# A change to a kernel

A Trainium2 kernel in raw Bass. Each change is traced through the code before it is run; then its result is given, and at the end why.

## The inputs

From the reference program:

~~~python
D_MODEL = 1024
BATCH = 1
SEQ = 512
DEPTH = 1
CHUNK = 64
N_LEFT_CHUNKS = 8
BAND = (N_LEFT_CHUNKS + 1) * CHUNK
HEAD_DIM = 64
N_HEADS_A = 8
N_HEADS_B = 8
WIDTH_A = N_HEADS_A * HEAD_DIM
WIDTH_B = N_HEADS_B * HEAD_DIM
POOL_WINDOWS = (2, 4, 8, 16)
N_POOL_GROUPS = len(POOL_WINDOWS)
POOL_GROUP_DIM = D_MODEL // 8
WIDTH_C = N_POOL_GROUPS * POOL_GROUP_DIM
N_BRANCHES = 3
MAX_REL_DIST = 2 * CHUNK
REL_TABLE = MAX_REL_DIST + CHUNK
D_FF = 2816
CONV_WIDTH = 3
Q_BLOCK = 128
EPS = 1e-6
IN_SIZES = (WIDTH_A, WIDTH_A, WIDTH_A, WIDTH_B, WIDTH_B, WIDTH_B, WIDTH_C,
            N_BRANCHES * D_MODEL)
IN_COLS = sum(IN_SIZES)
IN_SPLITS = [int(v) for v in np.cumsum(IN_SIZES)[:-1]]
kernel_name = "hybrid_chunk_causal_gated_branches"
_drawn_inputs = setup_inputs
def setup_inputs(seed: int = 0) -> dict:
    key = jax.random.key(seed)
    ks = jax.random.split(key, 20)
    f32 = jnp.float32
    n = lambda k, shape, s: jax.random.normal(k, shape, f32) * s
    L = DEPTH
    return {
        "x": n(ks[0], (BATCH, SEQ, D_MODEL), 1.0),
        "norm_mix": 1.0 + n(ks[1], (L, D_MODEL), 0.05),
        "w_in": n(ks[2], (L, D_MODEL, IN_COLS), D_MODEL ** -0.5),
        "b_gate": n(ks[3], (L, N_BRANCHES * D_MODEL), 0.1),
        "q_norm_a": 1.0 + n(ks[4], (L, HEAD_DIM), 0.05),
        "k_norm_a": 1.0 + n(ks[5], (L, HEAD_DIM), 0.05),
        "rel_bias_a": n(ks[6], (L, N_HEADS_A, REL_TABLE), 0.5),
        "w_pool": n(ks[7], (L, N_POOL_GROUPS, POOL_GROUP_DIM, POOL_GROUP_DIM), POOL_GROUP_DIM ** -0.5),
        "pool_scale": 1.0 + n(ks[8], (L, WIDTH_C), 0.1),
        "w_branch_a": n(ks[9], (L, WIDTH_A, D_MODEL), WIDTH_A ** -0.5),
        "w_branch_b": n(ks[10], (L, WIDTH_B, D_MODEL), WIDTH_B ** -0.5),
        "w_branch_c": n(ks[11], (L, WIDTH_C, D_MODEL), WIDTH_C ** -0.5),
        "w_out": n(ks[12], (L, D_MODEL, D_MODEL), D_MODEL ** -0.5),
        "norm_ffn": 1.0 + n(ks[13], (L, D_MODEL), 0.05),
        "w_up": n(ks[14], (L, D_MODEL, 2 * D_FF), D_MODEL ** -0.5),
        "conv_w": n(ks[15], (L, CONV_WIDTH, 2 * D_FF), CONV_WIDTH ** -0.5),
        "conv_b": n(ks[16], (L, 2 * D_FF), 0.02),
        "w_down": n(ks[17], (L, D_FF, D_MODEL), D_FF ** -0.5),
    }
def setup_inputs(seed=0):
    import zlib
    import numpy as np
    out = dict(_drawn_inputs(seed))
    spreads = {}
    factors = {'q_norm_a': 8.0, 'k_norm_a': 8.0, 'conv_b': 4.229}
    for name, (base, spread) in spreads.items():
        noise = np.random.default_rng([zlib.crc32(name.encode()), seed]).standard_normal(out[name].shape)
        drawn = base * np.exp(spread * noise) if base else spread * noise
        out[name] = __import__('jax').numpy.asarray(drawn.astype(out[name].dtype))
    for name, factor in factors.items():
        out[name] = (out[name] * factor).astype(out[name].dtype)
    return out
~~~

## The kernel

This version passes the check below. Parts that the changes do not touch are left out, as marked.

~~~python
import concourse.bass as bass
from concourse import mybir
from contextlib import ExitStack
FP32 = mybir.dt.float32
F32R = mybir.dt.float32r
ACT = mybir.ActivationFunctionType
ALU = mybir.AluOpType
P = 128
S = 512
TT = S // P
D = 1024
KD = D // P
HD = 64
PAIRS = 4
WB = 512
KB = WB // P
FF = 2816
KF = FF // P
# ... lines 19 to 21 left out
MASKED = -1e30
WINDOWS = (2, 4, 8, 16)
GROUPS = (3, 2, 1, 0)
UNIT = KD * P
# ... lines 26 to 28 left out
N_QK0 = 5
N_VB = 6
# ... lines 31 to 40 stand in the diff
PROJ = (0, 1)
HEAD = (5, 2)
# ... lines 43 to 50 left out
def build(nc, x, norm_mix, w_in, b_gate, q_norm_a, k_norm_a, rel_bias_a, w_pool, pool_scale,
          w_branch_a, w_branch_b, w_branch_c, w_out, norm_ffn, w_up, conv_w, conv_b, w_down, out):
    ctx = ExitStack()
    with ctx:
        def sb(name, shape, dt=FP32):
            return ctx.enter_context(nc.sbuf_tensor(name, shape, dt))
        def sem(name):
            return ctx.enter_context(nc.semaphore(name))
        def region(kb, *specs):
            with ExitStack() as scope:
                if kb:
                    scope.enter_context(nc.sbuf_tensor(f"below_{specs[0][0]}", [P, 256 * kb], FP32))
                return [scope.enter_context(nc.sbuf_tensor(n, s, d)) for n, s, d in specs]
        w_raw = sb("w_raw", [P, 2, UNIT])
        w_hi = sb("w_hi", [P, 2, UNIT], F32R)
        w_lo = sb("w_lo", [P, 2, UNIT], F32R)
        h_hi = sb("h_hi", [P, KD, S], F32R)
        h_lo = sb("h_lo", [P, KD, S], F32R)
        ident = sb("ident", [P, P])
# ... lines 70 to 84 left out
        CW0, CW1, BG, GM, GF = (0, 0), (0, 44), (0, 88), (0, 112), (0, 120)
        CW2, CB, PSC, GQ, GK = (1, 0), (1, 44), (1, 88), (1, 92), (1, 93)
        def pcol(where, i):
            t, c = where
            return par[:, t, c + i:c + i + 1] if isinstance(i, int) else par[:, t, bass.ds(i + c, 1)]
# ... lines 90 to 95 left out
        o_hi, o_lo, gates = region(0, ("o_hi", [P, 2 * KB, S], F32R), ("o_lo", [P, 2 * KB, S], F32R),
# ... lines 97 to 110 left out
        u_pad, = region(64, ("u_pad", [P, 4, 16 + S], FP32))
        win, = region(73, ("win", [P, 2, 16 + S], FP32))
        pl_hi, = region(80, ("pl_hi", [P, 2, S], F32R))
# ... lines 114 to 122 stand in the diff
        conv_in, conv_out, sg, r_ffn = region(
            92, ("conv_in", [P, 4, 2 + S], FP32), ("conv_out", [P, 4, S], FP32),
            ("sg", [P, 2, S], FP32), ("r_ffn", [P, S], FP32))
        raw_t, t_sum = region(16, ("raw_t", [P, 2, 2, WB], FP32), ("t_sum", [P, 4, WB], FP32))
        c1, c5, c6, u3 = region(16, ("c1", [P, 2, WB], FP32), ("c5", [P, 2, WB], FP32), ("c6", [P, 2, WB], FP32),
                                ("u3", [P, 2, WB], FP32))
        w_raw2, = region(76, ("w_raw2", [P, 2, UNIT], FP32))
        s13, = region(116, ("s13", [P, 2, S], FP32))
        sq_x1, r_hi, r_lo = region(132, ("sq_x1", [P, D], FP32), ("r_hi", [P, TT, P], F32R), ("r_lo", [P, TT, P], F32R))
# ... lines 132 to 137 stand in the diff
        gmix_landed, gmix_in_psum, gmix_ready = sem("gmix_landed"), sem("gmix_in_psum"), sem("gmix_ready")
# ... lines 139 to 145 stand in the diff
        par_in_psum, par_ready = sem("par_in_psum"), sem("par_ready")
        ssq_done, ln_done, exp0_done, tok_step, rstd_ready = (sem("ssq_done"), sem("ln_done"), sem("exp0_done"),
# ... lines 148 to 171 left out
        u_init, u_stored, win_step, pl_step, pl_ready = (sem("u_init"), sem("u_stored"), sem("win_step"),
                                                         sem("pl_step"), sem("pl_ready"))
        inv_step = sem("inv_step")
        win_ready = sem("win_ready")
        pl_hi_ready, pl_lo_ready, wp_hi_ready, wp_lo_ready = (sem("pl_hi_ready"), sem("pl_lo_ready"),
# ... lines 177 to 183 stand in the diff
            sem("x1_ssq"), sem("x1_ln"), sem("x1_exp"), sem("ffn_step"), sem("diag_ready"), sem("r_in_psum"),
            sem("r_ready"))
        cin_zero, cin_ready, tap_init, tap1_done, conv_done = (sem("cin_zero"), sem("cin_ready"), sem("tap_init"),
                                                    sem("tap1_done"), sem("conv_done"))
        sg_ready, act_ready = sem("sg_ready"), sem("act_ready")
        raw_landed, t_step, t_ready, t_stored = sem("raw_landed"), sem("t_step"), sem("t_ready"), sem("t_stored")
        d_landed = [sem(f"d_landed{i}") for i in range(4)]
# ... lines 191 to 201 left out
        def r32(ap):
            return ap.bitcast(FP32)
        def own(h):
            return slice(HD * h, HD * h + HD)
        def segs():
# ... lines 207 to 212 stand in the diff
        win_v0 = win_c[:, 0:2, V_A * P:V_A * P + WB]
        wa_v, wb_v, wc_v = (w[0].rearrange("(k p) (j c) -> p k j c", p=P, c=P)
                            for w in (w_branch_a, w_branch_b, w_branch_c))
        wo_v = w_out[0].rearrange("(k p) (h c) -> p k h c", p=P, h=2)
# ... lines 217 to 222 stand in the diff
        d_wlo = [w_lo[:, :, :], h_lo[:, 0:4, :].rearrange("p (u k) c -> p u (k c)", u=2)]
        out_v = out[0].rearrange("(t p) (h d) -> p t h d", p=P, h=2)
        @block.sync
        def _(sp):
            def x_load(t, g):
                c = slice(g * WB, g * WB + WB)
                sp.dma_start(x_in[:, t, c], xw[:, t, c]).then_inc(x_landed[t][g], 16)
            def load(n, slot, halves):
                if not (isinstance(n, int) and n < 2):
                    sp.wait_ge(lo_ready, n - 1)
                for i, src in enumerate(halves):
                    k, c = src.shape[1], src.shape[-1]
                    dst = w_raw[:, slot, i * k * c:(i + 1) * k * c].rearrange("p (k c) -> p k c", k=k)
                    sp.dma_start(dst, src).then_inc(w_landed[slot], 16)
# ... lines 237 to 264 left out
            def slot(s, qj, kj):
# ... lines 266 to 279 left out
            sp.wait_ge(negmax_ready, 8 * TT)
            sp.dma_start(wp_raw[:, :, :], w_pool[0].rearrange("g c e -> c g e")).then_inc(wp_landed, 16)
            for i in range(2):
                cols(b + 4 + i, i, win_v, GATE + 14 + i)
            with sp.Fori(0, KD // 2) as mm:
                for i in range(2):
                    m = mm * 2 + i
                    n = mm * 6 + (N_MERGE + 3 * i)
# ... lines 288 to 321 stand in the diff
                pair_load(p + 1)
            up_units(NP - 1)
            sums_store(NP - 1)
            def down_load(m, e, u, first, halves):
                if first and e == 0:
                    sp.wait_ge(lo_ready, N_DOWN - 1 + u)
                elif not first:
                    sp.wait_ge(d_lo, m - 3)
                for i, (dst, src) in enumerate(halves):
                    sp.dma_start(dst, src).then_inc(d_landed[2 * e + u], 16)
# ... lines 332 to 338 stand in the diff
                                                      (unit_half(e, 1, 1), sums_v[:, bass.ds(step, 1), 1, :])])
            def load_y(p, e):
                m = p * 2 + 2 * NP
# ... lines 342 to 363 left out
        def _(pool):
# ... lines 365 to 397 left out
            for i, g in enumerate(GROUPS):
                w = WINDOWS[g]
                pool.wait_ge(u_stored, i + 1)
                src, width, n = u_pad[:, g, :], 1, 0
                if i >= 1:
                    pool.wait_ge(pl_ready, i)
                while width < w:
                    lo = 2 * width - 1
                    dst = win[:, n % 2, :]
                    ins = pool.tensor_tensor(dst[:, lo:16 + S], src[:, lo:16 + S],
                                             src[:, lo - width:16 + S - width], ALU.add)
                    src, width, n = dst, 2 * width, n + 1
                    if width < w:
                        step += 1
# ... lines 412 to 417 stand in the diff
            act = nc.scalar.activation
            def hi(n, slot):
                a.wait_ge(w_landed[slot], ((n // 2 + 1) * 32) if isinstance(n, int) else 0)
                if not (isinstance(n, int) and n < 2):
                    a.wait_ge(unit_done, n - 1)
                act(w_hi[:, slot, :], w_raw[:, slot, :], ACT.Copy).then_inc(hi_ready, 1)
            def hi_at(n, slot, half):
                a.wait_ge(w_landed[slot], half * 32 + 32)
                a.wait_ge(unit_done, n - 1)
                act(w_hi[:, slot, :], w_raw[:, slot, :], ACT.Copy).then_inc(hi_ready, 1)
# ... lines 428 to 669 left out
            hi(b + 7, 1)
# ... lines 671 to 706 stand in the diff
            a.wait_ge(x1_ln, 1)
            act(tok[:, 3, :], tok[:, 2, :], ACT.Exp, scale=-0.5).then_inc(x1_exp, 1)
# ... lines 709 to 711 left out
            act(r_ffn[:, :], ps[:, 4, :], ACT.Copy).then_inc(r_ready, 1)
            def up(jj, first, last=False, step=None):
                for i in range(2):
                    j = jj * 2 + i
                    n = jj * 4 + (N_UP + 2 * i)
                    for gv in range(2):
                        e = 2 * i + gv
                        if last and i == 1:
                            down_hi(gv, 0, gv, 0)
                            if gv == 1:
                                down_hi(2, 1, 0, 0)
                        elif not (first and e in (0, 2)):
                            hi_at(n + gv + 2, gv, jj * 2 + (N_UP // 2 + i + 1))
                        a.wait_ge(cin_ready, jj * 4 + (e + 1))
                        if not first:
                            a.wait_ge(act_ready, jj * 2 + (i - 1))
                        act(conv_out[:, e, :], conv_in[:, e, 2:2 + S], ACT.Identity, scale=pcol(CW2, j + KF * gv),
                            bias=pcol(CB, j + KF * gv)).then_inc(tap_init, 1)
                        if step is not None and e == 1:
                            a_hi_x(step, step)
                    if last and i == 1:
                        down_hi(3, 1, 1, 0)
                    if first and i == 0:
                        hi(N_UP + 4, 0)
# ... lines 736 to 742 stand in the diff
                    a.wait_ge(d_done, m - 3)
                act(d_whi[e][:, u, 0:wide], d_raw[e][:, u, 0:wide], ACT.Copy).then_inc(d_hi, 1)
            def a_hi_x(step, e):
# ... lines 746 to 748 left out
                act(a_hi[:, e, 0:S], act_sb[:, step * 2, :], ACT.Copy).then_inc(a_hi_ready, 1)
                act(a_hi[:, e, S:UNIT], s13[:, e, :], ACT.Copy).then_inc(a_hi_ready, 1)
# ... lines 751 to 767 left out
            up(NP - 1, False, last=True, step=1)
            with a.Fori(0, 4) as kk:
                prepare_x(kk * 2 + 2, 0, kk + 1)
# ... lines 771 to 777 stand in the diff
            act(c5[:, :, :], ps[:, 6:8, :], ACT.Copy).then_inc(c_ready, 1)
            down_hi(2 * NP + 2, 0, 0, 6)
            a.wait_ge(p_done, 2)
            act(c6[:, :, :], ps[:, 0:2, :], ACT.Copy).then_inc(c_ready, 1)
# ... lines 782 to 790 left out
        def _(d):
            v = nc.vector
            def lo(n, slot):
                d.wait_ge(hi_ready, n + 1)
                v.tensor_tensor(w_lo[:, slot, :], w_raw[:, slot, :], r32(w_hi[:, slot, :]), ALU.subtract)\
                    .then_inc(lo_ready, 1)
# ... lines 797 to 1102 left out
            oc_split_lo(0)
            oc_split_lo(1)
# ... lines 1105 to 1171 stand in the diff
            v.tensor_scalar(ms, tok[:, 0, :], -0.5 / D, -0.5 * EPS, ALU.mult, ALU.add).then_inc(ffn_step, 1)
            d.wait_ge(x1_exp, 1)
            d.wait_ge(ffn_step, 1)
            v.tensor_tensor(c, r, r, ALU.mult).then_inc(ffn_step, 1)
            d.wait_ge(ffn_step, 2)
            v.tensor_tensor(c, c, ms, ALU.mult).then_inc(ffn_step, 1)
            d.wait_ge(ffn_step, 3)
            v.scalar_tensor_tensor(out=r1, in0=c, scalar=1.5, in1=r, op0=ALU.add, op1=ALU.mult).then_inc(ffn_step, 1)
# ... lines 1180 to 1209 left out
            def up(jj, last=False, step=None):
                for i in range(2):
                    n = jj * 4 + (N_UP + 2 * i)
                    for gv in range(2):
                        conv_input(jj, i, gv)
                        if last and i == 1:
                            down_lo(gv, 0, gv)
                            if gv == 1:
                                down_lo(2, 1, 0)
                        else:
                            lo(n + gv + 2, gv)
                        taps(jj, i, gv)
                        if gv == 1:
                            gated(jj, i)
# ... lines 1224 to 1232 stand in the diff
                conv_input(0, 0, 0)
                lo(N_UP + 3, 1)
# ... lines 1235 to 1249 left out
            def s_x(step, e):
# ... lines 1251 to 1253 left out
                a11, a21, a22 = act_sb[:, step * 2, 0:HT], act_sb[:, step * 2, HT:S], act_sb[:, step * 2 + 1, HT:S]
# ... lines 1255 to 1265 left out
            def s4(p):
                a21, a12 = act_sb[:, p * 2, HT:S], act_sb[:, p * 2 + 1, 0:HT]
# ... lines 1268 to 1278 left out
            def prepare_y(p, e):
                m = p * 2 + 2 * NP
                s4(p)
                down_lo(m, e, 0)
# ... lines 1283 to 1289 stand in the diff
            down_lo(3, 1, 1)
            with d.Fori(0, 4) as kk:
                prepare_x(kk * 2 + 2, 0)
                prepare_x(kk * 2 + 3, 1)
# ... lines 1294 to 1301 stand in the diff
            d.wait_ge(d_done, 2 * NP)
            d.wait_ge(u_step, 1)
            v.tensor_tensor(u3[:, :, :], ps[:, 2:4, :], c6[:, :, :], ALU.add).then_inc(u_step, 1)
            prepare_y(4, 1)
            d.wait_ge(u_step, 2)
            v.tensor_tensor(rows_of(2, 1), rows_of(2, 1), u3[:, :, :], ALU.add).then_inc(u_step, 1)
# ... lines 1308 to 1327 left out
            for q in range(2):
                o = slice(q * HT, q * HT + HT)
                v.tensor_tensor(out_sb[:, 6, o], ps[:, 1, o], x1[:, 3, o], ALU.add).then_inc(out_ready, 1)
        @block.tensor
        def _(pe):
            mm3 = nc.tensor.matmul
            def product(dst, l_hi, l_lo, r_hi, r_lo, start, stop, **kw):
# ... lines 1335 to 1350 stand in the diff
                    mm3(ps[:, V_A_BANKS[0], :], ones_heads[:, :], h_lo[:, 0, :], start=True, stop=True)
# ... lines 1352 to 1355 left out
            nc.tensor.transpose(ps[:, 0, 0:KD], g_row[:, :], ident[0:KD, 0:KD]).then_inc(gmix_in_psum, 1)
# ... lines 1357 to 1365 left out
            def value_product(bank, k, t, c, slot):
                tk = slice(t * P, t * P + P)
# ... lines 1368 to 1536 left out
            def merge(mm, i, first):
# ... lines 1538 to 1558 left out
                pe.wait_ge(lo_ready, n + 3)
# ... lines 1560 to 1563 left out
                last.then_inc(unit_done, 1)
            merge(0, 0, True)
            merge(0, 1, True)
# ... lines 1567 to 1603 stand in the diff
                pe.wait_ge(diag_ready, 1)
                mm3(ps[:, 4, :], ones_all[:, :], r_lo[:, :, :], start=True, stop=False)
                mm3(ps[:, 4, :], ones_all[:, :], r_hi[:, :, :], start=False, stop=True).then_inc(r_in_psum, 1)
            def up(jj, first):
                for i in range(2):
                    for gv in range(2):
                        e = 2 * i + gv
# ... lines 1611 to 1617 stand in the diff
            def quarter(bank, e, a_at, u, h, start, stop, banks=False):
                c = slice(h * WB, h * WB + WB)
                for i in range(2):
                    tk = slice(a_at * HT + i * P, a_at * HT + i * P + P)
# ... lines 1622 to 1671 left out
def kernel(**inputs):
# ... lines 1673 to 1678 left out
    for name in _INS:
        a = _np.ascontiguousarray(inputs[name])
        arrays[f"in_{name}_dram"] = a
        args.append(nc.dram_tensor(f"in_{name}_dram", a.shape, _mybir.dt.from_np(a.dtype), kind="ExternalInput").ap())
    args.append(nc.dram_tensor("out_0_dram", (1, S, D), _mybir.dt.float32, kind="ExternalOutput").ap())
# ... lines 1684 to 1686 left out
~~~

## The check

Each version is built for the chip and then run in the instruction-level simulator with its race detector on. The run must end, and the outputs must be finite and agree with the reference within bounds. A version can fail by a data race, a semaphore race, a deadlock, NaN or inf, wrong values, a read of memory that it has not written, or a refusal by the build. The simulator fills memory that was never written with NaN and refuses most reads of bytes that still belong to an earlier tile.

## Change 1, to the kernel above

~~~diff
--- before.py
+++ after.py
@@ -31,10 +31,14 @@
 N_SLOT = 10
 N_MERGE = N_SLOT + 4 * 8 + 2
 N_OUT = N_MERGE + 3 * KD
-N_UP = N_OUT + KD
+N_UP = N_OUT
 N_DOWN = N_UP + 2 * KF
 NP = KF // 2
 HT = S // 2
+NO = KD // 2
+MX = 7 * HT
+H2_ORDER = (4, 5, 6, 7, 0, 1, 2, 3)
+H2_BANK = (2, 3, 6, 7, 0, 1, 4, 5)
 S_OFF = (896, 1024, 512, 0)
 T_OFF = (0, 512, 1024, 896)
 SCORES = 1280
@@ -114,9 +118,14 @@
         wp_hi, wp_lo, wp_raw = region(89, ("wp_hi", [P, 4, P], F32R), ("wp_lo", [P, 4, P], F32R),
                                       ("wp_raw", [P, 4, P], FP32))
         pl_lo, pl = region(96, ("pl_lo", [P, 2, S], F32R), ("pl", [P, S], FP32))
-        x_re, m_hi, m_lo, oc_hi, oc_lo = region(
-            64, ("x_re", [P, TT, D], FP32), ("m_hi", [P, KD, S], F32R), ("m_lo", [P, KD, S], F32R),
-            ("oc_hi", [P, KB, S], F32R), ("oc_lo", [P, KB, S], F32R))
+        wraw_o, wsum_o = region(64, ("wraw_o", [P, 2, 2, WB], FP32), ("wsum_o", [P, 4, WB], FP32))
+        mx_hi01, mx_lo01 = region(80, ("mx_hi01", [P, 2, MX], F32R), ("mx_lo01", [P, 2, MX], F32R))
+        mx_hi23, mx_lo23 = region(32, ("mx_hi23", [P, 2, 8 * HT], F32R), ("mx_lo23", [P, 2, 8 * HT], F32R))
+        w_raw2o, = region(108, ("w_raw2o", [P, 2, UNIT], FP32))
+        oc_hi, oc_lo = region(112, ("oc_hi", [P, KB, S], F32R), ("oc_lo", [P, KB, S], F32R))
+        mp, mst = region(128, ("mp", [P, 2, S], FP32), ("mst", [P, 4 * HT], FP32))
+        o1, o5, o7, o_u2 = region(128, ("o1", [P, 2, WB], FP32), ("o5", [P, 2, WB], FP32), ("o7", [P, 2, WB], FP32),
+                                  ("o_u2", [P, 2, WB], FP32))
         mg, = region(136, ("mg", [P, 4, S], FP32))
         x1, = region(0, ("x1", [P, TT, D], FP32))
         act_sb, = region(32, ("act", [P, KF, S], FP32))
@@ -132,6 +141,7 @@
         a_hi, a_lo = region(124, ("a_hi", [P, 2, UNIT], F32R), ("a_lo", [P, 2, UNIT], F32R))
         out_sb, = region(92, ("out_sb", [P, 8, S], FP32))
         ps = ctx.enter_context(nc.psum_tensor("ps", [P, 8, S], FP32))
+        out_sums_dram = nc.dram_tensor("out_sums", (NO, P, 4 * WB), FP32, kind="Internal").ap()
         sums_dram = nc.dram_tensor("down_sums", (NP, P, 4 * WB), FP32, kind="Internal").ap()
         frow_dram = nc.dram_tensor("rel_bias_rows", (8, REL_ROW), FP32, kind="Internal").ap()
         x_landed = [[sem(f"x_landed{t}_{g}") for g in range(2)] for t in range(TT)]
@@ -139,7 +149,12 @@
         rows_landed, rel_landed, bias_landed, frow_stored = (sem("rows_landed"), sem("rel_landed"),
                                                              sem("bias_landed"), sem("frow_stored"))
         wp_landed = sem("wp_landed")
-        xre_landed = sem("xre_landed")
+        x1_landed = sem("x1_landed")
+        ow_hi, ow_lo, ow_done = sem("ow_hi"), sem("ow_lo"), sem("ow_done")
+        mst_step, mst_ready, mx_hi_ready, mx_lo_ready = (sem("mst_step"), sem("mst_ready"), sem("mx_hi_ready"),
+                                                         sem("mx_lo_ready"))
+        op_kept, x1_step = sem("op_kept"), sem("x1_step")
+        set_landed, set_stored = sem("set_landed"), sem("set_stored")
         w_landed = [sem("w_landed0"), sem("w_landed1")]
         hi_ready, lo_ready, unit_done = sem("hi_ready"), sem("lo_ready"), sem("unit_done")
         const_step, const_ready, rows_zero = sem("const_step"), sem("const_ready"), sem("rows_zero")
@@ -177,7 +192,6 @@
                                                               sem("wp_hi_ready"), sem("wp_lo_ready"))
         mix_done, oc_hi_ready, oc_lo_ready = sem("mix_done"), sem("oc_hi_ready"), sem("oc_lo_ready")
         sig_ab, sig_c, mg_step, mg_ready = sem("sig_ab"), sem("sig_c"), sem("mg_step"), sem("mg_ready")
-        m_hi_ready, m_lo_ready = sem("m_hi_ready"), sem("m_lo_ready")
         x1_acc, x1_ready, x1_t_done, h2_hi, h2_lo = (sem("x1_acc"), sem("x1_ready"), sem("x1_t_done"), sem("h2_hi"),
                                                      sem("h2_lo"))
         x1_ssq, x1_ln, x1_exp, ffn_step, diag_ready, r_in_psum, r_ready = (
@@ -207,6 +221,10 @@
             return [(qt, S_OFF[qt], P * (qt + 1)) for qt in (3, 2, 1, 0)]
         def seg2(qt):
             return S_OFF[qt] + (0, 1, 2, 3)[(3, 2, 0, 1).index(qt)]
+        def factors(buf01, buf23, p):
+            return buf01[:, p, :] if p < 2 else buf23[:, p - 2, 0:MX]
+        def rows_of(t, h):
+            return x1[:, t:t + 2, h * S:h * S + S]
         xw = x[0].rearrange("(t p) d -> p t d", p=P)
         win_v = w_in[0].rearrange("(k p) (j c) -> p k j c", p=P, c=P)
         win_c = w_in[0].rearrange("(k p) c -> p k c", p=P)
@@ -217,6 +235,8 @@
         wu_v = w_up[0].rearrange("(k p) (j c) -> p k j c", p=P, c=P)
         wd_v = w_down[0].rearrange("(q k p) (h c) -> p q k h c", k=2, p=P, h=2)
         sums_v = sums_dram.rearrange("q p (j c) -> p q j c", c=WB)
+        out_sums_v = out_sums_dram.rearrange("q p (j c) -> p q j c", c=WB)
+        o_raw = [w_raw[:, :, :], w_raw2o[:, :, :]]
         act_pairs = act_sb[:, :, :].rearrange("p (q k) c -> p q (k c)", k=2)
         d_raw = [w_raw[:, :, :], w_raw2[:, :, :]]
         d_whi = [w_hi[:, :, :], h_hi[:, 0:4, :].rearrange("p (u k) c -> p u (k c)", u=2)]
@@ -288,34 +308,61 @@
                     load(n, i, [wa_v[:, :, m, :], wb_v[:, :, m, :]])
                     cols(n + 1, 1 - i, win_v, m + (GATE + 2 * KD))
                     load(n + 2, i, [wc_v[:, 0:2, m, :], wc_v[:, 2:4, m, :]])
-            sp.wait_ge(pl_ready, 4)
-            sp.dma_start(x_re[:, :, :], xw).then_inc(xre_landed, 16)
             def pair_load(p):
                 sp.dma_start(raw_t[:, :, :, :].rearrange("p (o k) h c -> p o k (h c)", o=1),
                              wd_v[:, bass.ds(p, 1), :, :, :].rearrange("p o k h c -> p o k (h c)")).then_inc(raw_landed, 16)
             def sums_store(p):
-                sp.wait_ge(t_ready, p + 1)
+                sp.wait_ge(t_ready, p + (NO + 1))
                 sp.dma_start(sums_v[:, bass.ds(p, 1), :, :],
                              t_sum[:, :, :].rearrange("p (o j) c -> p o j c", o=1)).then_inc(t_stored, 16)
-            def out_units(k0):
-                for k in (k0, k0 + 1):
-                    load(N_OUT + k, k % 2, [wo_v[:, k:k + 1, h, :] for h in range(2)])
-            out_units(0)
-            out_units(2)
-            sp.wait_ge(unit_done, N_OUT)
-            pair_load(0)
-            out_units(4)
-            sums_store(0)
-            pair_load(1)
-            out_units(6)
-            sums_store(1)
+            def out_load(m, halves):
+                s, u = m // 2, m % 2
+                if m < 2:
+                    sp.wait_ge(lo_ready, N_OUT - 1 + u)
+                elif m == 3:
+                    sp.wait_ge(unit_done, N_OUT)
+                elif m > 3:
+                    sp.wait_ge(ow_lo, m - 3)
+                for dst, src in halves:
+                    sp.dma_start(dst, src).then_inc(d_landed[2 * (s % 2) + u], 16)
+            def out_half(m, i):
+                return o_raw[m // 2 % 2][:, m % 2:m % 2 + 1, i * WB:i * WB + WB]
+            def out_x(p, u):
+                m = 2 * p + u
+                sp.wait_ge(set_stored, 16 * p + 16)
+                if u == 0:
+                    out_load(m, [(out_half(m, 0), wo_v[:, 2 * p:2 * p + 1, 0, :]),
+                                 (out_half(m, 1), out_sums_v[:, p:p + 1, 0, :])])
+                else:
+                    out_load(m, [(out_half(m, 0), out_sums_v[:, p:p + 1, 2, :]),
+                                 (out_half(m, 1), out_sums_v[:, p:p + 1, 1, :])])
+            def out_y(p):
+                m = 2 * NO + 2 * p
+                out_load(m, [(out_half(m, h), wo_v[:, 2 * p + 1:2 * p + 2, h, :]) for h in range(2)])
+                out_load(m + 1, [(o_raw[p % 2][64 * r:64 * r + 64, 1:2, 0:WB],
+                                  out_sums_v[64 * r:64 * r + 64, p:p + 1, 3, :]) for r in range(2)])
+            out_x(1, 0)
+            out_x(0, 0)
+            out_x(0, 1)
+            out_x(1, 1)
+            for p in (2, 3):
+                for u in range(2):
+                    out_x(p, u)
+            sp.dma_start(x1[:, :, :], xw).then_inc(x1_landed, 16)
+            out_y(0)
             pair_load(2)
-            def up_units(p):
+            for p in range(1, NO):
+                out_y(p)
+            def up_units(p, first=False):
                 for i in range(2):
+                    if first and i == 0:
+                        sp.wait_ge(ow_lo, 4 * NO - 3)
                     cols(p * 4 + (N_UP + 2 * i), 0, wu_v, p * 2 + i)
+                    if first and i == 0:
+                        sp.wait_ge(ow_lo, 4 * NO - 2)
                     cols(p * 4 + (N_UP + 2 * i + 1), 1, wu_v, p * 2 + (KF + i))
-            with sp.Fori(0, 2) as p:
-                up_units(p)
+            up_units(0, first=True)
+            up_units(1)
             with sp.Fori(2, NP - 1) as p:
                 up_units(p)
                 sums_store(p)
@@ -332,7 +379,10 @@
             def unit_half(e, u, i):
                 return d_raw[e][:, u:u + 1, i * WB:i * WB + WB]
             def load_x(step, e, first=False):
-                sp.wait_ge(t_stored, step * 16 + 16)
+                if first:
+                    sp.wait_ge(set_stored, 16 * (NO + 1 + step))
+                else:
+                    sp.wait_ge(t_stored, step * 16 - 16)
                 down_load(step * 2, e, 0, first, [(unit_half(e, 0, 0), wd_v[:, bass.ds(step, 1), 0, 0, :]),
                                                   (unit_half(e, 0, 1), sums_v[:, bass.ds(step, 1), 0, :])])
                 down_load(step * 2 + 1, e, 1, first, [(unit_half(e, 1, 0), sums_v[:, bass.ds(step, 1), 2, :]),
@@ -412,6 +462,15 @@
                         ins.then_inc(win_step, 1)
                         pool.wait_ge(win_step, step)
                 ins.then_inc(win_ready, 1)
+            pool.wait_ge(pl_ready, 4)
+            for q in range(NO + 2):
+                if q < NO:
+                    rows_q, sums_q = wo_v[:, 2 * q:2 * q + 2, :, :], out_sums_v[:, q:q + 1, :, :]
+                else:
+                    rows_q, sums_q = wd_v[:, q - NO, :, :, :], sums_v[:, q - NO:q - NO + 1, :, :]
+                pool.dma_start(wraw_o[:, :, :, :], rows_q).then_inc(set_landed, 16)
+                pool.wait_ge(t_ready, q + 1)
+                pool.dma_start(sums_q, wsum_o[:, :, :].rearrange("p (o j) c -> p o j c", o=1)).then_inc(set_stored, 16)
         @block.scalar
         def _(act_e):
             a = act_e
@@ -671,36 +730,78 @@
             oc_split_hi(2)
             oc_split_hi(3)
             a.wait_ge(gate_stored, 2 * KD)
-            with a.Fori(0, KD // 2) as mm:
-                for i in range(2):
-                    m = mm * 2 + i
-                    n = mm * 6 + (N_MERGE + 3 * i)
-                    h3 = mm * 3
-                    for br in range(2):
-                        g = gates[:, m + KD * br, :]
-                        last = act(g, g, ACT.Sigmoid)
-                    last.then_inc(sig_ab, 1)
-                    hi_at(n + 2, i, h3 + ((N_MERGE + 3 * i + 2) // 2))
-                    hi_at(n + 3, 1 - i, h3 + ((N_MERGE + 3 * i + 3) // 2))
-                    a.wait_ge(unit_done, n + 2)
-                    act(mg[:, 3, :], ps[:, 4 * i + 2, :], ACT.Sigmoid, bias=pcol(BG, m + 2 * KD)).then_inc(sig_c, 1)
-                    hi_at(n + 4, i, h3 + ((N_MERGE + 3 * i + 4) // 2))
-                    a.wait_ge(mg_ready, m + 1)
-                    act(m_hi[:, m, :], mg[:, 0, :], ACT.Copy).then_inc(m_hi_ready, 1)
+            def out_hi(m):
+                s, u = m // 2, m % 2
+                wide = WB if m >= 2 * NO and u == 1 else UNIT
+                a.wait_ge(d_landed[2 * (s % 2) + u], (m // 4 + 1) * 32)
+                if m < 4:
+                    a.wait_ge(unit_done, N_OUT if m == 1 else N_OUT - 1)
+                else:
+                    a.wait_ge(ow_done, m - 3)
+                act(d_whi[s % 2][:, u, 0:wide], o_raw[s % 2][:, u, 0:wide], ACT.Copy).then_inc(ow_hi, 1)
+            def factors_hi(p):
+                a.wait_ge(mst_ready, p + 1)
+                dst = factors(mx_hi01, mx_hi23, p)
+                act(dst[:, 0:HT], mp[:, 0, 0:HT], ACT.Copy)
+                act(dst[:, HT:5 * HT], mst[:, :], ACT.Copy)
+                act(dst[:, 5 * HT:MX], mp[:, 1, :], ACT.Copy).then_inc(mx_hi_ready, 1)
+            for m in range(KD):
+                i, n, last_m = m % 2, N_MERGE + 3 * m, m == KD - 1
+                for br in range(2):
+                    g = gates[:, m + KD * br, :]
+                    last = act(g, g, ACT.Sigmoid)
+                last.then_inc(sig_ab, 1)
+                hi(n + 2, i)
+                if last_m:
+                    out_hi(0)
+                else:
+                    hi(n + 3, 1 - i)
+                a.wait_ge(unit_done, n + 2)
+                if m:
+                    a.wait_ge(mg_ready, m)
+                act(mg[:, 3, :], ps[:, 4 * i + 2, :], ACT.Sigmoid, bias=pcol(BG, m + 2 * KD)).then_inc(sig_c, 1)
+                if last_m:
+                    out_hi(1)
+                else:
+                    hi(n + 4, i)
+                if m >= 2 and i == 0:
+                    factors_hi(m // 2 - 1)
             a.preload_act_table_set("natural_log_exp_and_others")
             def x1_square(t):
-                a.wait_ge(x1_ready, t + 1 if t < TT - 1 else TT + 1)
+                a.wait_ge(x1_ready, 3 if t < 2 else t + 2)
                 act(sq_x1[:, :], x1[:, t, :], ACT.Square, accum_out=tok[:, 0, t:t + 1]).then_inc(x1_ssq, 1)
                 a.wait_ge(x1_ssq, t + 1)
-            for u in range(2, KD):
-                hi(N_OUT + u, u % 2)
+            def kept(dst, bank):
+                act(dst[:, :, :], ps[:, bank:bank + 2, :], ACT.Copy).then_inc(op_kept, 1)
+            def h2_split_hi(j):
+                k = H2_ORDER[j]
+                a.wait_ge(x1_t_done, j + 1)
+                act(h_hi[:, k, :], ps[:, H2_BANK[k], :], ACT.Copy, scale=pcol(GF, k)).then_inc(h2_hi, 1)
+            for m in (2, 3, 4):
+                out_hi(m)
+            factors_hi(NO - 1)
+            for m in range(5, 10):
+                out_hi(m)
+            a.wait_ge(x1_acc, 1)
+            a.wait_ge(mx_lo_ready, NO)
+            kept(o1, 0)
+            a.wait_ge(ow_done, 2 * NO - 1)
+            kept(o5, 2)
+            out_hi(10)
+            a.wait_ge(ow_done, 2 * NO)
+            kept(o7, 6)
+            for m in range(11, 4 * NO):
+                out_hi(m)
+            a.wait_ge(ow_done, 4 * NO - 3)
             hi(N_UP, 0)
+            a.wait_ge(ow_done, 4 * NO - 2)
+            hi(N_UP + 1, 1)
             x1_square(0)
+            for j in range(4):
+                h2_split_hi(j)
             x1_square(1)
-            hi(N_UP + 1, 1)
-            for k in range(KD):
-                a.wait_ge(x1_t_done, k + 1)
-                act(h_hi[:, k, :], ps[:, k, :], ACT.Copy, scale=pcol(GF, k)).then_inc(h2_hi, 1)
+            for j in range(4, KD):
+                h2_split_hi(j)
             x1_square(2)
             x1_square(3)
             act(tok[:, 2, :], tok[:, 0, :], ACT.Ln, scale=1.0 / D, bias=eps[:, :]).then_inc(x1_ln, 1)
@@ -736,7 +837,7 @@
                     a.wait_ge(conv_done, jj * 4 + (2 * i + 1))
                     act(sg[:, i, :], conv_out[:, 2 * i, :], ACT.Silu).then_inc(sg_ready, 1)
             def down_hi(m, e, u, use, wide=UNIT):
-                a.wait_ge(d_landed[2 * e + u], use * 32 + 32)
+                a.wait_ge(d_landed[2 * e + u], use * 32 + (32 * NO + 32))
                 if isinstance(m, int) and m < 4:
                     a.wait_ge(unit_done, N_DOWN - 1 if m == 0 else N_DOWN)
                 else:
@@ -771,7 +872,7 @@
                 prepare_x(kk * 2 + 3, 1, kk + 1)
             prepare_x(10, 0, 5)
             prepare_y(0, 1, 5)
-            a.wait_ge(t_stored, NP * 16)
+            a.wait_ge(t_stored, (NP - 2) * 16)
             a.wait_ge(p_done, 1)
             act(c1[:, :, :], ps[:, 4:6, :], ACT.Copy).then_inc(c_ready, 1)
             a.wait_ge(d_done, 2 * NP - 1)
@@ -1105,67 +1206,116 @@
             lo(b + 7, 1)
             oc_split_lo(2)
             oc_split_lo(3)
-            def merge(mm, i, first):
-                m = mm * 2 + i
-                n = mm * 6 + (N_MERGE + 3 * i)
-                bank = 4 * i
-                gm = [gates[:, m + KD * br, :] for br in range(2)]
+            def sums_first(raw, sums):
+                v.tensor_tensor(sums[:, 0:2, :], raw[:, :, 1, :], raw[:, 0, :, :], ALU.subtract).then_inc(t_step, 1)
+            def sums_second(q, raw, sums):
+                d.wait_ge(t_step, q * 2 + 1)
+                v.tensor_tensor(sums[:, 2, :], raw[:, 1, 1, :], sums[:, 0, :], ALU.subtract).then_inc(t_step, 1)
+                d.wait_ge(t_step, q * 2 + 2)
+                v.tensor_tensor(sums[:, 3, :], raw[:, 1, 0, :], sums[:, 2, :], ALU.subtract).then_inc(t_ready, 1)
+            def set_of_sums(q):
+                d.wait_ge(set_landed, q * 16 + 16)
+                if q:
+                    d.wait_ge(set_stored, q * 16)
+                sums_first(wraw_o, wsum_o)
+                sums_second(q, wraw_o, wsum_o)
+            def out_lo(m):
+                s, u = m // 2, m % 2
+                wide = WB if m >= 2 * NO and u == 1 else UNIT
+                d.wait_ge(ow_hi, m + 1)
+                v.tensor_tensor(d_wlo[s % 2][:, u, 0:wide], o_raw[s % 2][:, u, 0:wide], r32(d_whi[s % 2][:, u, 0:wide]),
+                                ALU.subtract).then_inc(ow_lo, 1)
+            def factor_sums(p):
+                a11, a21, a12, a22 = mp[:, 0, 0:HT], mp[:, 0, HT:S], mp[:, 1, 0:HT], mp[:, 1, HT:S]
+                s2, s1, s3, s4 = (mst[:, q * HT:q * HT + HT] for q in range(4))
+                d.wait_ge(mg_ready, 2 * p + 2)
+                v.tensor_tensor(s1, a21, a22, ALU.add)
+                v.tensor_tensor(s3, a11, a21, ALU.subtract).then_inc(mst_step, 1)
+                d.wait_ge(mst_step, 2 * p + 1)
+                v.tensor_tensor(s2, s1, a11, ALU.subtract).then_inc(mst_step, 1)
+                d.wait_ge(mst_step, 2 * p + 2)
+                v.tensor_tensor(s4, a12, s2, ALU.subtract).then_inc(mst_ready, 1)
+            def factors_lo(p):
+                d.wait_ge(mx_hi_ready, p + 1)
+                dst, h = factors(mx_lo01, mx_lo23, p), factors(mx_hi01, mx_hi23, p)
+                v.tensor_tensor(dst[:, 0:HT], mp[:, 0, 0:HT], r32(h[:, 0:HT]), ALU.subtract)
+                v.tensor_tensor(dst[:, HT:5 * HT], mst[:, :], r32(h[:, HT:5 * HT]), ALU.subtract)
+                v.tensor_tensor(dst[:, 5 * HT:MX], mp[:, 1, :], r32(h[:, 5 * HT:MX]), ALU.subtract).then_inc(mx_lo_ready, 1)
+            for m in range(KD):
+                i, n, bank, last_m = m % 2, N_MERGE + 3 * m, 4 * (m % 2), m == KD - 1
                 lo(n + 2, i)
-                if not first:
-                    d.wait_ge(m_lo_ready, m)
                 d.wait_ge(sig_ab, m + 1)
                 d.wait_ge(unit_done, n + 1)
-                v.tensor_tensor(mg[:, 0, :], ps[:, bank, :], gm[0], ALU.mult)
-                v.tensor_tensor(mg[:, 1, :], ps[:, bank + 1, :], gm[1], ALU.mult).then_inc(mg_step, 1)
+                if m:
+                    d.wait_ge(mg_ready, m)
+                v.tensor_tensor(mg[:, 0, :], ps[:, bank, :], gates[:, m, :], ALU.mult)
+                v.tensor_tensor(mg[:, 1, :], ps[:, bank + 1, :], gates[:, m + KD, :], ALU.mult).then_inc(mg_step, 1)
                 d.wait_ge(mg_step, m * 3 + 1)
                 v.tensor_tensor(mg[:, 0, :], mg[:, 0, :], mg[:, 1, :], ALU.add).then_inc(mg_step, 1)
-                lo(n + 3, 1 - i)
+                if last_m:
+                    out_lo(0)
+                else:
+                    lo(n + 3, 1 - i)
+                if m >= 2 and i == 0:
+                    factors_lo(m // 2 - 1)
                 d.wait_ge(sig_c, m + 1)
                 d.wait_ge(unit_done, n + 3)
                 v.tensor_tensor(mg[:, 2, :], ps[:, bank + 3, :], mg[:, 3, :], ALU.mult).then_inc(mg_step, 1)
                 d.wait_ge(mg_step, m * 3 + 3)
-                v.tensor_tensor(mg[:, 0, :], mg[:, 0, :], mg[:, 2, :], ALU.add).then_inc(mg_ready, 1)
-                lo(n + 4, i)
-                d.wait_ge(m_hi_ready, m + 1)
-                at = m
-                v.tensor_tensor(m_lo[:, at, :], mg[:, 0, :], r32(m_hi[:, at, :]), ALU.subtract).then_inc(m_lo_ready, 1)
-            merge(0, 0, True)
-            merge(0, 1, False)
-            with d.Fori(1, KD // 2) as mm:
-                merge(mm, 0, False)
-                merge(mm, 1, False)
-            def sums_first(p):
-                d.wait_ge(raw_landed, p * 16 + 16)
-                if not (isinstance(p, int) and p == 0):
-                    d.wait_ge(t_stored, p * 16)
-                v.tensor_tensor(t_sum[:, 0:2, :], raw_t[:, :, 1, :], raw_t[:, 0, :, :], ALU.subtract).then_inc(t_step, 1)
-            def sums_second(p):
-                d.wait_ge(t_step, p * 2 + 1)
-                v.tensor_tensor(t_sum[:, 2, :], raw_t[:, 1, 1, :], t_sum[:, 0, :], ALU.subtract).then_inc(t_step, 1)
-                d.wait_ge(t_step, p * 2 + 2)
-                v.tensor_tensor(t_sum[:, 3, :], raw_t[:, 1, 0, :], t_sum[:, 2, :], ALU.subtract).then_inc(t_ready, 1)
-            for u in range(2, KD):
-                lo(N_OUT + u, u % 2)
-                if u in (3, 5):
-                    sums_first((u - 3) // 2)
-                    sums_second((u - 3) // 2)
+                if m >= 2:
+                    d.wait_ge(mx_lo_ready, m // 2)
+                v.tensor_tensor(mp[:, i, :], mg[:, 0, :], mg[:, 2, :], ALU.add).then_inc(mg_ready, 1)
+                if last_m:
+                    out_lo(1)
+                else:
+                    lo(n + 4, i)
+                if i == 1 and not last_m:
+                    factor_sums(m // 2)
+                if 1 <= m <= NO + 2:
+                    set_of_sums(m - 1)
+            out_lo(2)
+            out_lo(3)
+            factor_sums(NO - 1)
+            out_lo(4)
+            factors_lo(NO - 1)
+            for m in range(5, 10):
+                out_lo(m)
+            d.wait_ge(op_kept, 1)
+            d.wait_ge(x1_acc, 2)
+            v.tensor_tensor(o_u2[:, :, :], ps[:, 4:6, :], o1[:, :, :], ALU.add).then_inc(x1_step, 1)
+            out_lo(10)
+            d.wait_ge(x1_landed, 16)
+            d.wait_ge(x1_step, 1)
+            v.tensor_tensor(rows_of(2, 1), rows_of(2, 1), o_u2[:, :, :], ALU.add).then_inc(x1_step, 1)
+            out_lo(11)
+            d.wait_ge(op_kept, 2)
+            d.wait_ge(x1_step, 2)
+            v.tensor_tensor(rows_of(2, 1), rows_of(2, 1), o5[:, :, :], ALU.add).then_inc(x1_step, 1)
+            out_lo(12)
+            d.wait_ge(op_kept, 3)
+            d.wait_ge(x1_step, 3)
+            v.tensor_tensor(rows_of(2, 1), rows_of(2, 1), o7[:, :, :], ALU.add).then_inc(x1_ready, 1)
+            out_lo(13)
+            v.tensor_tensor(rows_of(0, 1), rows_of(0, 1), o_u2[:, :, :], ALU.add).then_inc(x1_step, 1)
+            out_lo(14)
+            v.tensor_tensor(rows_of(2, 0), rows_of(2, 0), o_u2[:, :, :], ALU.add).then_inc(x1_step, 1)
+            out_lo(15)
             lo(N_UP, 0)
-            d.wait_ge(xre_landed, 16)
-            for t in range(TT - 1):
-                d.wait_ge(x1_acc, t + 1)
-                v.tensor_tensor(x1[:, t, :].rearrange("p (h c) -> p h c", h=2), ps[:, 2 * t:2 * t + 2, :],
-                                x_re[:, t, :].rearrange("p (h c) -> p h c", h=2), ALU.add).then_inc(x1_ready, 1)
-            for h in range(2):
-                c = slice(h * S, h * S + S)
-                if h == 0:
-                    d.wait_ge(x1_acc, TT)
-                else:
-                    d.wait_ge(unit_done, N_OUT + KD)
-                v.tensor_tensor(x1[:, TT - 1, c], ps[:, 6 + h, :], x_re[:, TT - 1, c], ALU.add).then_inc(x1_ready, 1)
             lo(N_UP + 1, 1)
-            for k in range(KD):
-                d.wait_ge(h2_hi, k + 1)
-                v.scalar_tensor_tensor(out=h_lo[:, k, :], in0=ps[:, k, :], scalar=pcol(GF, k), in1=r32(h_hi[:, k, :]),
+            d.wait_ge(x1_acc, 3)
+            v.tensor_tensor(rows_of(0, 0), rows_of(0, 0), ps[:, 0:2, :], ALU.add).then_inc(x1_ready, 1)
+            d.wait_ge(ow_done, 4 * NO - 1)
+            d.wait_ge(x1_step, 5)
+            v.tensor_tensor(rows_of(0, 1), rows_of(0, 1), ps[:, 2:4, :], ALU.add).then_inc(x1_ready, 1)
+            for t in (2, 3):
+                if t == 2:
+                    d.wait_ge(x1_acc, 4)
+                else:
+                    d.wait_ge(ow_done, 4 * NO)
+                v.tensor_tensor(x1[:, t, 0:S], x1[:, t, 0:S], ps[:, t + 4, :], ALU.add).then_inc(x1_ready, 1)
+            for j, k in enumerate(H2_ORDER):
+                d.wait_ge(h2_hi, j + 1)
+                v.scalar_tensor_tensor(out=h_lo[:, k, :], in0=ps[:, H2_BANK[k], :], scalar=pcol(GF, k), in1=r32(h_hi[:, k, :]),
                                        op0=ALU.mult, op1=ALU.subtract).then_inc(h2_lo, 1)
             ms, r, c, r1 = (tok[:, i, :] for i in (1, 3, 4, 5))
             d.wait_ge(x1_ssq, TT)
@@ -1224,9 +1374,12 @@
                         if step is not None and (i, gv) == (0, 0):
                             s_x(step, step)
                         if not last and (i, gv) == (0, 1):
-                            sums_first(jj + 1)
+                            d.wait_ge(raw_landed, jj * 16)
+                            if not (isinstance(jj, int) and jj == 1):
+                                d.wait_ge(t_stored, jj * 16 - 16)
+                            sums_first(raw_t, t_sum)
                         if not last and (i, gv) == (1, 0):
-                            sums_second(jj + 1)
+                            sums_second(jj + (NO + 1), raw_t, t_sum)
                         if step is not None and (i, gv) == ((0, 1) if last else (1, 1)):
                             a_lo_x(step, step)
             def up_first():
@@ -1283,7 +1436,8 @@
                 a_lo_y(p, e)
                 down_lo(m + 1, e, 1, WB)
             up_first()
-            with d.Fori(1, NP - 2) as jj:
+            up(1)
+            with d.Fori(2, NP - 2) as jj:
                 up(jj)
             up(NP - 2, step=0)
             up(NP - 1, last=True, step=1)
@@ -1294,8 +1448,6 @@
             prepare_x(10, 0)
             for p in range(3):
                 prepare_y(p, (p + 1) % 2)
-            def rows_of(t, h):
-                return x1[:, t:t + 2, h * S:h * S + S]
             d.wait_ge(c_ready, 3)
             v.tensor_tensor(c6[:, :, :], c6[:, :, :], c1[:, :, :], ALU.add).then_inc(u_step, 1)
             prepare_y(3, 0)
@@ -1335,16 +1487,16 @@
                 mm3(dst, l_hi, r_lo, start=start, stop=False, **kw)
                 mm3(dst, l_hi, r_hi, start=False, stop=False, **kw)
                 return mm3(dst, l_lo, r_hi, start=False, stop=stop, **kw)
-            def tile_of(n, slot, bank, channels_ready=None, midway=None, midway_at=KD // 2):
+            def tile_of(n, slot, bank, channels_ready=None, midway=None, midway_at=KD // 2, order=range(KD)):
                 pe.wait_ge(lo_ready, n + 1)
-                for k in range(KD):
+                for j, k in enumerate(order):
                     c = slice(k * P, k * P + P)
                     if channels_ready is not None:
-                        pe.wait_ge(channels_ready, k + 1)
-                    if midway is not None and k == midway_at:
+                        pe.wait_ge(channels_ready, j + 1)
+                    if midway is not None and j == midway_at:
                         midway()
                     last = product(ps[:, bank, :], w_hi[:, slot, c], w_lo[:, slot, c], h_hi[:, k, :], h_lo[:, k, :],
-                                   k == 0, k == KD - 1)
+                                   j == 0, j == KD - 1)
                 last.then_inc(unit_done, 1)
             def warm(i):
                 for _ in range(WARM[i]):
@@ -1567,37 +1719,64 @@
             with pe.Fori(1, KD // 2) as mm:
                 merge(mm, 0, False)
                 merge(mm, 1, False)
-            def out_unit(k, slot, first=False, last=False):
-                pe.wait_ge(lo_ready, k + (N_OUT + 1))
-                pe.wait_ge(m_lo_ready, k + 1)
-                for b8 in range(8):
-                    t, h = b8 // 2, b8 % 2
-                    if first and b8 == 4:
-                        pe.wait_ge(mg_ready, KD)
-                    tk, c = slice(t * P, t * P + P), slice(h * S, h * S + S)
-                    done = product(ps[:, b8, :], m_hi[:, k, tk], m_lo[:, k, tk], w_hi[:, slot, c], w_lo[:, slot, c],
-                                   first, last)
-                    if last and (h == 1 or t == TT - 1) and b8 < 7:
-                        done.then_inc(x1_acc, 1)
-                done.then_inc(unit_done, 1)
+            def out_quarter(p, bank, at, e, u, h, start, stop, **kw):
+                f_hi, f_lo, c = factors(mx_hi01, mx_hi23, p), factors(mx_lo01, mx_lo23, p), slice(h * WB, h * WB + WB)
+                each = []
+                for i in range(2):
+                    tk = slice(at * HT + i * P, at * HT + i * P + P)
+                    each.append(product(ps[:, bank + i, :], f_hi[:, tk], f_lo[:, tk], d_whi[e][:, u, c], d_wlo[e][:, u, c],
+                                        start, stop, **kw))
+                return each
             pe.wait_ge(mg_ready, KD - 1)
-            for k in range(KD):
-                out_unit(k, k % 2, first=k == 0, last=k == KD - 1)
+            for p in range(NO):
+                start, stop, e = p == 0, p == NO - 1, p % 2
+                pe.wait_ge(mx_lo_ready, p + 1)
+                pe.wait_ge(ow_lo, 2 * p + 1)
+                first = out_quarter(p, 0, 0, e, 0, 0, start, stop)
+                if stop:
+                    first[1].then_inc(x1_acc, 1)
+                out_quarter(p, 2, 2, e, 0, 1, start, stop)[1].then_inc(ow_done, 1)
+                pe.wait_ge(ow_lo, 2 * p + 2)
+                if start:
+                    pe.wait_ge(mg_ready, KD)
+                sixth = out_quarter(p, 4, 1, e, 1, 0, start, stop)
+                if stop:
+                    sixth[1].then_inc(x1_acc, 1)
+                out_quarter(p, 6, 3, e, 1, 1, start, stop)[1].then_inc(ow_done, 1)
+            for p in range(NO):
+                start, stop, e, m = p == 0, p == NO - 1, p % 2, 2 * NO + 2 * p
+                pe.wait_ge(ow_lo, m + 1)
+                if start:
+                    pe.wait_ge(op_kept, 1)
+                second = out_quarter(p, 0, 5, e, 0, 0, False, stop, skip_group_check=True)
+                if stop:
+                    second[1].then_inc(x1_acc, 1)
+                if start:
+                    pe.wait_ge(op_kept, 2)
+                out_quarter(p, 2, 4, e, 0, 1, False, stop, skip_group_check=True)[1].then_inc(ow_done, 1)
+                pe.wait_ge(ow_lo, m + 2)
+                if start:
+                    pe.wait_ge(op_kept, 3)
+                fourth = out_quarter(p, 6, 6, e, 1, 0, False, stop, skip_group_check=True)
+                if stop:
+                    fourth[0].then_inc(x1_acc, 1)
+                fourth[1].then_inc(ow_done, 1)
             def x1_transposes(t, k0, k1):
                 for k in range(k0, k1):
-                    last = nc.tensor.transpose(ps[:, k, t * P:t * P + P], x1[:, t, k * P:k * P + P], ident[:, :])
+                    last = nc.tensor.transpose(ps[:, H2_BANK[k], t * P:t * P + P], x1[:, t, k * P:k * P + P], ident[:, :])
                 return last
             pe.wait_ge(x1_ready, 2)
-            x1_transposes(0, 0, 4)
-            x1_transposes(1, 0, 4)
+            x1_transposes(2, 4, KD)
+            x1_transposes(3, 4, KD)
             pe.wait_ge(x1_ready, 3)
-            x1_transposes(2, 0, 4)
-            pe.wait_ge(x1_ready, 4)
+            for k in range(4, KD):
+                x1_transposes(0, k, k + 1)
+                x1_transposes(1, k, k + 1).then_inc(x1_t_done, 1)
+            for t in range(2):
+                x1_transposes(t, 0, 2)
+            pe.wait_ge(x1_ready, 5)
             for k in range(4):
-                x1_transposes(3, k, k + 1).then_inc(x1_t_done, 1)
-            pe.wait_ge(x1_ready, 5)
-            for k in range(4, KD):
-                for t in range(TT):
+                for t in (2, 3) if k < 2 else range(TT):
                     last = x1_transposes(t, k, k + 1)
                 last.then_inc(x1_t_done, 1)
             def spread_r():
@@ -1611,7 +1790,8 @@
                         if not first:
                             pe.wait_ge(cin_ready, jj * 4 + (e - 3))
                         tile_of(jj * 4 + (N_UP + e), gv, e, channels_ready=h2_lo if first and e == 0 else None,
-                                midway=spread_r if first and e == 1 else None, midway_at=KD - 2)
+                                midway=spread_r if first and e == 1 else None, midway_at=KD - 1,
+                                order=H2_ORDER if first and e == 0 else range(KD))
             up(0, True)
             with pe.Fori(1, KF // 2) as jj:
                 up(jj, False)
~~~

### Trace

1. The diff in order.
 - Constants: `N_UP = N_OUT` and new NO=4, MX=1792, H2 orders.
 - Regions: `x_re`, `m_hi`, `m_lo` go. New are wraw_o, wsum_o, mx_*, w_raw2o, mp, mst, o1/o5/o7/o_u2.
 - A DRAM tensor `out_sums` and semaphores ow_*, mst_*, mx_*, op_kept, x1_step, set_*.
 - SP: seven-product loads, x1 loaded in place, pair_load(2) only.
 - load_x: waits on set_stored or t_stored.
 - Pool: six load/store sets.
 - ACT and DVE: merge unrolled, factors, sums, out_hi/out_lo, new x1 sums.
 - PE: out_quarter passes, transposes in H2_BANK order, `tile_of(order=)`.

2. Space in KiB from the region base. gates 32-64, wraw_o 64-72, wsum_o 72-80, mx_hi01 80-94, mx_lo01 94-108, w_raw2o 108-116, oc_hi 112-120, mp 128-132, mst 132-136, mg 136-144. mx_hi23 32-48 and mx_lo23 48-64 lie on gates; act_sb 32-76 lies on all of 32-76. The top stays at 144, so there is no growth.

3. Is gates overwritten too early? Factor p=2 uses 32-39 and 48-55, which are gates 0..3 and 8..11. ACT writes them at m=6 after `mst_ready` 3, given by DVE at m=5, past their last read at m=3. p=3 follows mst_ready 4, after m=7. Both closed.

4. w_raw2o half 1 lies on oc_hi. `elif m == 3: sp.wait_ge(unit_done, N_OUT)` puts that load after the last merge unit. Half 0 waits on set_stored 32 and starts where mx_lo01 ends, at 108. The later x1 load at 0-16 and pair_load(2) at 16-24 follow the same SP wait, so o_hi and o_lo are free.

5. Numbering: N_MERGE=44, N_OUT=N_UP=68, N_DOWN=112. `hi(68,0)` wants w_landed 35*32, the even units 0..68. Slot 0 raw data is free at ow_lo 13 (m=12), slot 1 at 14. ow_done 13 and 14 guard w_hi. This agrees.

6. d_landed: m=0..15 gives four uses of 32 per semaphore, 128 in all, and down_hi adds `32 * NO`. Reload m waits on ow_lo m-3, hence on the previous landing. No two uses share a count.

7. Merge, m=2. DVE does lo(n+3), then factors_lo(0), waiting on mx_hi_ready 1. ACT reaches factors_hi(0) after hi(n+4), which needs lo_ready n+3 for the load and unit n+2 done; DVE has issued both lo(n+2) and lo(n+3). There is no cycle. mp is rewritten after mx_lo_ready 1; mst is rewritten at m=3, also after it. For m=7, out_hi(0) needs lo_ready 67 and unit_done 67, and out_hi(1) needs unit_done 68; none needs a later DVE act.

8. Algebra. s1=a21+a22, s2=s1-a11, s3=a11-a21, s4=a12-s2; sums are T1=b12-b11, T3=b22-b12, T2=b22-T1 and b21-T2. Banks 0,2,4,6 hold a11·b11, s1·T1, s2·T2, s3·T3. The second pass adds a12·b21, s4·b22, a22·(b21-T2). c22=o_u2+o5+o7, c12=o_u2+banks 2-3, c21=o_u2+banks 6-7, c11=banks 0-1. Correct. The second pass has start False; the Trainium skill's PSUM page says bits stay set until a first_mm on that bank and quadrant, so it accumulates.

9. Out waits. ow_done reaches 8 after pass one: kept(o5) at 7, kept(o7) at 8. PE pass two needs op_kept 1,2,3; ACT's out_hi(10) between them needs ow_done 7 and ow_lo 7, both met. DVE out_lo(5..9) finish before its op_kept wait. x1_acc runs 1..4, x1_step 1..5, x1_ready 1..5. No cycle appears.

10. Transposes. k=4..7 go to banks 0,1,4,5 after x1_ready 2, when banks 0-1 have been read and 4-5 long before. Banks 2-3 come after x1_ready 3, banks 6-7 after 5. x1_t_done order is 4,5,6,7,0..3, as H2_ORDER. h_hi[0:4], still weight storage for m=14,15, is written only from j=4, after PE finished them. The first up tile writes bank 0 after h2_lo 1, the reader of bank 0. The r product in bank 4 follows all eight channels.

11. o1 over mp waits on mx_lo_ready 4; sq_x1 at 132-136 over o5 waits on x1_ready 3. Both close.

12. Sum sets. DVE makes q=0..5 at m=1..6, each after set_landed and set_stored q*16. t_ready reaches 6, then p=2..10 bring 15; `sums_store(p)` waits p+5. t_stored ends at 144=(NP-2)*16. The counts hold.

13. Who observes the last store out of wsum_o, q=5, giving set_stored 96? Pool issues it and ends. DVE's highest wait is `d.wait_ge(set_stored, q * 16)` = 80. out_x goes to 64. Only `load_x` with step 1 waits on `16 * (NO + 1 + step)` = 96, on SP, and the loads are defined and called after `up_units(NP - 1)`.

14. Who next writes 72-80? act_sb index 20 is 32+40=72 to 74, the first row of wsum_o. By the pair indexing `act_sb[:, step * 2, ...]`, index 20 belongs to jj=10, i=0, written by `gated(jj, i)` at (0, gv=1) of the last up. gated's body is left out. DVE's first wait that could carry set_stored 96 is in down_lo under `last and i == 1`, after that gated. Weight loads for units of jj=10 were issued by SP before load_x. So no printed chain orders the DMA read of wsum_o before this DVE write. The skill's DMA page gives only the completion semaphore as ordering.

15. Index 21 (74-76) is written at i=1 after down_lo; it may be covered. w_raw2 at 76-84 is covered by SP's wait of 96. wraw_o (64-72) is covered by set_landed 96 on DVE.

16. The arithmetic, counts and slot reuse hold. One pair is left without an edge: the Pool store of set 5 reading wsum_o, and the DVE write of act row 20. In time they lie far apart, so values should be right; a detector that asks for an ordering edge would report it. The forecast is a data race, with real doubt about the omitted gated lines and about the detector's view of a long finished transfer.

Verdict before the run: it fails with a data race (chance of passing: 54 in 100).

### Result

The version failed with a data race.

~~~text
RaceCondition: Single-core race (core 0)
WRITE(act) without proper synchronization with prior op READ(wsum_o) that updates set_stored to 96, but this WRITE only waited on set_stored >= 80. The prior op is SDMA packets on SWDGE queue 0 (qPoolDynamic) engines 0,1,2,3,4,5,6,7,8,9,10,11,12,13,14,15 (#20 on engine 0).
Prior Instruction I-846 :  PL DMACopy wait:S[t_ready]>=6 out=[dt.float32@down_sums_set+262144:[[2048, 128], [1, 2048]]] in=[dt.float32@wsum_o_set:[[2048, 128], [1, 2048]]] queue=qPoolDynamic mode=Copy oob_is_err=True cce_op=AluOpType.bypass single_packet=False ant_dge_precooked=False  update:S[set_stored]+=16
Current Instruction I-3352 : DVE TensorTensor wait:S[conv_done]>=42 out=[dt.float32@act_set+10240:[[11264, 128], [1, 512]]] in=[dt.float32@sg_set:[[1024, 128], [1, 512]], dt.float32@conv_out_set+512:[[2048, 128], [1, 512]]] op=AluOpType.mult  update:S[act_ready]++1
~~~

## Trying a fix

Steps 13 and 14 found this fault: I-846 is the Pool store of set 5 out of `wsum_o`, completing at `set_stored` 96, and I-3352 writes act row 20 (10240 / 512) at jj=10, i=0, after Vector has waited only for 80.

~~~diff
--- before.py
+++ after.py
@@ -1441,4 +1441,5 @@
                 up(jj)
             up(NP - 2, step=0)
+            d.wait_ge(set_stored, 16 * (NO + 2))
             up(NP - 1, last=True, step=1)
             down_lo(3, 1, 1)
~~~

Six stores of 16 bring `set_stored` to exactly 96, so the new wait covers the whole read before rows 20 and 21 are written. The last store needs only `t_ready` 6, which Vector gave during the merge, so no cycle arises. No space or count changes. Row 1 of `down_sums` and `w_raw2` already follow a wait for 96. What remains is a fault hidden later in the down projection, where waits were renumbered. Chance of passing: 90 in 100.

The patched version passed the check.

The run confirms that one wait for `set_stored` 96 closes the race, and it shows no second fault behind it, so the forecast's worry about renumbered waits did not come true. The patched version was not run on a chip. The patch cures the fault and keeps the whole change. It gives up only the overlap of the sixth store with Vector's last `up`. That row 1 of `down_sums` and `w_raw2` already follow a wait for 96 is read from `load_x`; its calls stand in left-out lines, so the printed code alone does not show it.

## Why change 1 failed

An engine that overwrites bytes which a DMA reads must be ordered after that DMA's completion, for instance by its own wait for the full count or through a chain of waits from an engine that has made it; the Trainium skill's DMA page makes the completion semaphore the ordering available. Here Vector had waited only for 80, and nothing else ordered its write after the store that brings 96. Before the change `x_re` lay over those bytes: Vector waited for `xre_landed` and was itself the reader, and before its later write it waited on `h2_hi`, which follows the `x1_ready` of those reads through PE and ACT. On a chip the store would very likely have ended many up steps earlier, but nothing guarantees it; not run.

The trace in hindsight. The forecast was right, by the real cause; steps 13 and 14 decided it. One detail of step 3 is false: ACT writes only 32-39 (`mx_hi23`), while 48-55 is `mx_lo23`, written by DVE in `factors_lo(2)` at m=6. Its conclusion stands, since both writes come after the last read of those gates at m=3. Step 14 left `gated` open because its body is omitted; the message shows its write as a `TensorTensor` that waits on `conv_done`. The doubt in step 16, whether a long finished transfer would still be reported, is settled: the checker goes by the semaphore edge. Step 15's "may be covered" for row 21 is not settled by the message, but the printed call `down_lo(2, 1, 0)` comes before that write and likely depends on the load that follows SP's wait for 96. In the patched version DVE's own wait covers both rows.

To carry over. When a staging buffer overlaid by a later tensor is stored in a loop whose refill waits for the previous store, check that the later overwrite is also ordered after the final store, by the writing engine's own wait or through another engine that has waited for it, here for 96 rather than 80.
